# A change to a kernel

A Trainium2 kernel in raw Bass for eight cores. Each change is traced through the code before it is run; then its result is given, and at the end why.

## The inputs

From the reference program:

~~~python
D_MODEL = 1024
BATCH = 4
SEQ = 8192
DEPTH = 1
ATT_HEADS = 8
ATT_KV_HEADS = 2
ATT_HEAD_DIM = 64
WINDOW = 128
ATT_BLOCK = 128
RET_HEADS = 4
RET_QK_DIM = 64
RET_V_DIM = 128
RET_CHUNK = 128
ROT_BASE = 10000.0
ATT_WIDTH = ATT_HEADS * ATT_HEAD_DIM
ATT_KV_WIDTH = ATT_KV_HEADS * ATT_HEAD_DIM
RET_QK_WIDTH = RET_HEADS * RET_QK_DIM
RET_WIDTH = RET_HEADS * RET_V_DIM
MIX_WIDTH = ATT_WIDTH + RET_WIDTH
IN_SPLITS = (ATT_WIDTH, ATT_KV_WIDTH, ATT_KV_WIDTH, ATT_WIDTH,
             RET_QK_WIDTH, RET_QK_WIDTH, RET_WIDTH, RET_WIDTH)
IN_WIDTH = sum(IN_SPLITS)
RMS_EPS = 1e-6
GN_EPS = 1e-6
NEG_INF = -1e30
kernel_name = "hymba_swa_sink_retention_hybrid"
def setup_inputs(seed: int = 0) -> dict:
    key = jax.random.key(seed)
    ks = jax.random.split(key, 8)
    x = jax.random.normal(ks[0], (BATCH, SEQ, D_MODEL), jnp.float32)
    norm_g = 1.0 + 0.02 * jax.random.normal(ks[1], (DEPTH, D_MODEL), jnp.float32)
    w_in = jax.random.normal(ks[2], (DEPTH, D_MODEL, IN_WIDTH), jnp.float32) * D_MODEL ** -0.5
    att_sinks = 0.5 * jax.random.normal(ks[3], (DEPTH, ATT_HEADS), jnp.float32)
    ret_gn_g = 1.0 + 0.02 * jax.random.normal(ks[4], (DEPTH, RET_WIDTH), jnp.float32)
    w_out = jax.random.normal(ks[5], (DEPTH, MIX_WIDTH, D_MODEL), jnp.float32) * MIX_WIDTH ** -0.5
    final_g = 1.0 + 0.02 * jax.random.normal(ks[6], (D_MODEL,), jnp.float32)
    return {"x": x, "norm_g": norm_g, "w_in": w_in, "att_sinks": att_sinks,
            "ret_gn_g": ret_gn_g, "w_out": w_out, "final_g": final_g}
~~~

## The kernel

This version passes the check below. Parts that the changes do not touch are left out, as marked.

~~~python
import math
from contextlib import ExitStack
import numpy as np
import ml_dtypes
import concourse.bass as bass
import concourse.mybir as mybir
from concourse.bass_utils import run_bass_kernel_spmd
F32 = mybir.dt.float32
BF16 = mybir.dt.bfloat16
AF = mybir.ActivationFunctionType
ALU = mybir.AluOpType
AX = mybir.AxisListType
D = 1024
NCORES = 8
SEQ = 8192
HALF = SEQ // 2
CH = 128
RMS_EPS = 1e-6
GN_EPS = 1e-6
NEG = -30000.0
# ... lines 21 to 29 stand in the diff
    bin_us=0.5,
    bias={"dve": 1.5},
    bias_pre={},
# ... lines 33 to 38 stand in the diff
WA = 1280
WB = 1536
class Buf:
    __slots__ = ("name", "last_w", "readers", "excl", "owner")
    def __init__(self, name, excl=False):
        self.owner = None
        self.name = name
        self.last_w = None
        self.readers = []
        self.excl = excl
class Op:
    __slots__ = ("eng", "fn", "deps", "signals", "val", "queue", "inc", "wait_all", "idx", "cost", "t0", "t1",
                 "urg", "alts", "is_dma", "tag")
    def __init__(self, alts, queue, inc, wait_all, is_dma):
        self.alts = alts
        self.eng = next(iter(alts)) if len(alts) == 1 else None
        self.fn = alts[self.eng] if self.eng else None
# ... lines 56 to 63 left out
        self.cost = {}
# ... lines 65 to 67 left out
class Sched:
# ... lines 69 to 76 left out
    def add(self, eng, fn=None, reads=(), writes=(), dmaq=None, wait_all=False, cost=None):
        if isinstance(eng, str):
            alts = {eng: fn}
        elif isinstance(eng, dict):
            alts = dict(eng)
        else:
            alts = {e: fn for e in eng}
        if dmaq is None:
            op = Op(alts, None, 1, False, False)
        else:
            op = Op(alts, dmaq, 16, wait_all, True)
# ... lines 88 to 173 left out
    def schedule(self, window=40, lat=0.2, dma_lat=4.5, urgency=True, bin_us=0.5, bias=None, bias_pre=None):
# ... lines 175 to 204 left out
        while remaining:
# ... lines 206 to 237 left out
            _, e, op, st = best
# ... lines 239 to 275 left out
    def emit(self, nc, block, sems, final_waits):
        engmap = {"pe": block.tensor, "act": block.scalar, "dve": block.vector,
                  "pool": block.gpsimd, "sp": block.sync}
        for eng in self.ENGS:
            stream = self.streams[eng]
            def body(e, stream=stream, eng=eng):
# ... lines 282 to 290 left out
                if eng == "sp":
# ... lines 292 to 295 left out
def build_program(NP, NM, opts=None):
    NT = NP + NM
    opts = dict(DEFAULT_OPTS, **(opts or {}))
    nc = bass.Bass("TRN2", target_bir_lowering=False)
    S = Sched()
    es = ExitStack()
    def dram(name, shape, dt, kind="ExternalInput"):
        return nc.dram_tensor(name, list(shape), dt, kind=kind).ap()
    x_d = dram("x_all", [NT * CH, D], F32)
    tab_d = dram("tabs", [NT * CH, 512], F32)
    wa_d = dram("w_a", [D, WA], F32)
    wb_d = dram("w_b", [D, WB], F32)
# ... lines 308 to 318 stand in the diff
    def sb(name, shape, dt):
        return es.enter_context(nc.sbuf_tensor(name, list(shape), dt))
    Wa = sb("Wa", [128, 8, WA], BF16)
# ... lines 322 to 335 stand in the diff
    neghalf = sb("neghalf", [128, 8], F32)
    cst = sb("cst", [128, 8], F32)
    sinkmax = sb("sinkmax", [128, 1], F32)
    ones_bf = sb("ones_bf", [128, 128], BF16)
    sinks2 = sb("sinks2", [128, 8], F32)
    b_const = Buf("const")
    b_Wa_kv, b_Wa_rest, b_Wb, b_Wo = ([Buf(f"{n}{k}") for k in range(8)] for n in ("Wakv", "War", "Wb", "Wo"))
    b_Wa = b_Wa_kv + b_Wa_rest
    NST = 3
    wstage = [sb(f"wstage{i}", [128, max(WA, WB)], F32) for i in range(NST)]
    b_wstage = [Buf(f"wstage{i}") for i in range(NST)]
    def slots(name, n, shape, dt):
        return [sb(f"{name}{i}", shape, dt) for i in range(n)], [Buf(f"{name}{i}") for i in range(n)]
    NX = 7
    xs, b_xs = slots("xs", NX, [128, D], F32)
    NTB = 5
    tb, b_tb = slots("tb", NTB, [128, 512], F32)
    junk = sb("junk", [128, D], BF16)
    b_junk = Buf("junk")
    stat, b_stat = slots("stat", 4, [128, 4], F32)
    hh, b_hh = slots("hh", 2, [128, D], BF16)
# ... lines 357 to 371 stand in the diff
    b_PT = [[Buf(f"PT{i}_{u}") for u in range(2)] for i in range(2)]
    sqq, b_sqq = slots("sqq", 1, [128, 512], BF16)
    sqk, b_sqk = slots("sqk", 1, [128, 128], BF16)
    Mq, b_Mq = slots("Mq", 2, [128, 2], F32)
# ... lines 376 to 391 stand in the diff
    yy, b_yy = slots("yy", 2, [128, D], F32)
    stat2, b_stat2 = slots("stat2", 2, [128, 4], F32)
# ... lines 394 to 400 stand in the diff
        lst = pools[pool]
        i = lst[rr[pool] % len(lst)]
        rr[pool] += 1
        return banks[i], b_bank[i]
    def alloc_pair(pool):
        lst = pools[pool]
        rr[pool] += rr[pool] % 2
        i = lst[rr[pool] % len(lst)]
        rr[pool] += 2
        return ps_all[:, i * 512:(i + 2) * 512], [b_bank[i], b_bank[i + 1]]
    qnames = ["pe", "act", "dve", "pool", "const", "constB"]
# ... lines 412 to 415 left out
    def dma(eng_ap_out, eng_ap_in):
        return lambda e: e.dma_start(out=eng_ap_out, in_=eng_ap_in)
# ... lines 418 to 422 left out
    def cp(out, in_, engines=("act", "dve")):
        engines = _flt(engines)
        d = {}
        for en in engines:
            if en == "act":
                d[en] = lambda e: e.activation(out=out, in_=in_, func=AF.Copy)
            else:
                d[en] = lambda e: e.tensor_copy(out=out, in_=in_)
        return d
    def tt(out, in0, in1, op, engines=("dve", "pool")):
        engines = _flt(engines)
        return {en: (lambda e: e.tensor_tensor(out=out, in0=in0, in1=in1, op=op)) for en in engines}
    def scale_rows(out, in_, col, n, engines=("act", "dve", "pool")):
        engines = _flt(engines)
        d = {}
        for en in engines:
            if en == "act":
                d[en] = lambda e: e.activation(out=out, in_=in_, func=AF.Copy, scale=col)
            elif en == "dve":
                d[en] = lambda e: e.tensor_scalar(out=out, in0=in_, scalar1=col, scalar2=None, op0=ALU.mult)
# ... lines 443 to 452 stand in the diff
    def emit_late_consts():
        for t, d_ in consts_late:
            lc = S.add("sp", dma(t[:], d_[:, :]), writes=[Buf("c")], dmaq="constB", wait_all=True)
# ... lines 456 to 462 stand in the diff
    S.add("pool", lambda e: e.memset(cst[:, 1:2], -1.0), writes=[b_misc])
    S.add("pool", lambda e: e.memset(ones_bf[:], 1.0), writes=[b_misc])
    S.add("pool", lambda e: e.memset(cst[:, 2:3], -0.5 * ATT_SCALE), writes=[b_misc])
# ... lines 466 to 478 stand in the diff
    S.add("dve", lambda e: e.tensor_reduce(out=sinkmax[:], in_=sinks[:], axis=AX.X, op=ALU.max),
          reads=[b_const], writes=[b_misc])
# ... lines 481 to 489 stand in the diff
        si = cast_rr[0] % NST
        cast_rr[0] += 1
# ... lines 492 to 507 stand in the diff
        sx = c % NX
        S.add("sp", dma(xs[sx][:], x_d[c * CH:(c + 1) * CH, :]), writes=[b_xs[sx]], dmaq=f"xl{sx}")
        S.add("sp", dma(tb[c % NTB][:], tab_d[c * CH:(c + 1) * CH, :]), writes=[b_tb[c % NTB]], dmaq=f"tl{c % NTB}")
    def st_front(c):
        sx, st = c % NX, c % 4
        S.add("act", lambda e: e.activation(out=hh[c % 2][:], in_=xs[sx][:], func=AF.Square,
                                            accum_out=stat[st][:, 0:1]),
              reads=[b_xs[sx]], writes=[b_hh[c % 2], b_stat[st]])
        S.add("dve", lambda e: e.tensor_scalar(out=stat[st][:, 1:2], in0=stat[st][:, 0:1], scalar1=1.0 / D,
                                               scalar2=RMS_EPS, op0=ALU.mult, op1=ALU.add),
              reads=[b_stat[st]], writes=[b_stat[st]])
        S.add("pool", lambda e: e.tensor_tensor(out=stat[st][:, 2:3], in0=stat[st][:, 1:2],
                                                in1=neghalf[:, 0:1], op=ALU.pow),
              reads=[b_stat[st], b_misc], writes=[b_stat[st]])
        S.add(scale_rows(hh[c % 2][:], xs[sx][:], stat[st][:, 2:3], D,
                         engines=(opts["hscale_main"] if is_main(c) else opts["hscale_pre"])),
              reads=[b_xs[sx], b_stat[st]], writes=[b_hh[c % 2]])
    def st_T(c):
        bank, bb = alloc("A")
        pb = bank.bitcast(BF16)
        for kb in range(8):
            S.add("pe", lambda e, kb=kb: e.transpose(pb[:, kb * 128:(kb + 1) * 128],
                                                     hh[c % 2][:, kb * 128:(kb + 1) * 128], ident_bf[:]),
                  reads=[b_hh[c % 2], b_const], writes=[bb])
        S.add(cp(hT[c % 2][:], pb[:, 0:1024]), reads=[bb], writes=[b_hT[c % 2]])
    def mm_tok(bank, bb, c0, W, b_W, w0, n, c):
        for kb in range(8):
            S.add("pe", lambda e, kb=kb: e.matmul(bank[:, c0:c0 + n], lhsT=hT[c % 2][:, kb * 128:(kb + 1) * 128],
                                                  rhs=W[:, kb, w0:w0 + n], start=(kb == 0), stop=(kb == 7)),
                  reads=[b_hT[c % 2]] + b_W, writes=[bb])
    def mm_feat(bank, bb, c0, W, b_W, w0, c):
        for kb in range(8):
            S.add("pe", lambda e, kb=kb: e.matmul(bank[:, c0:c0 + 128], lhsT=W[:, kb, w0:w0 + 128],
                                                  rhs=hT[c % 2][:, kb * 128:(kb + 1) * 128],
                                                  start=(kb == 0), stop=(kb == 7)),
# ... lines 543 to 551 stand in the diff
        s2, t3, q3 = c % 2, c % NTB, c % 3
        if nqk == 2:
            src = bank[:, 0:512].rearrange("p (g t i) -> p g t i", g=8, t=2)
            cC = tb[t3][:, 0:256].rearrange("p (g i) -> p g i", g=8)
            cS = tb[t3][:, 256:512].rearrange("p (g i) -> p g i", g=8)
# ... lines 557 to 565 left out
        o = qk[q3][:, w0:w0 + wd].rearrange("p (g t i) -> p g t i", g=ng, t=2)
        S.add("dve", lambda e: e.tensor_tensor(out=u, in0=src, in1=cC.unsqueeze(2).to_broadcast([128, ng, 2, 32]),
                                               op=ALU.mult),
              reads=[bb, b_tb[t3]], writes=[b_rotu[0]])
        S.add("dve", lambda e: e.tensor_tensor(out=w, in0=src, in1=cS.unsqueeze(2).to_broadcast([128, ng, 2, 32]),
                                               op=ALU.mult),
              reads=[bb, b_tb[t3]], writes=[b_rotw[0]])
        S.add(tt(o[:, :, 0, :], u[:, :, 0, :], w[:, :, 1, :], ALU.subtract),
              reads=[b_rotu[0], b_rotw[0]], writes=[b_qk[q3]])
        S.add(tt(o[:, :, 1, :], w[:, :, 0, :], u[:, :, 1, :], ALU.add),
              reads=[b_rotu[0], b_rotw[0]], writes=[b_qk[q3]])
    def ev_rv(c, bank, bb, c0=0):
        S.add(cp(rv[c % 3][:], bank[:, c0:c0 + 512]), reads=[bb], writes=[b_rv[c % 3]])
# ... lines 579 to 595 stand in the diff
    def shift_chain(c):
        s2 = c % 2
        T_ = tmpc[s2]
        S.add("dve", lambda e: e.tensor_tensor(out=T_[:, 0:1], in0=Mk[c % 3][:, 0:1], in1=Mk[(c - 1) % 3][:, 0:1],
                                               op=ALU.max),
              reads=[b_Mk[c % 3], b_Mk[(c - 1) % 3]], writes=[b_tmpc[s2]])
        S.add("dve", lambda e: e.tensor_tensor(out=T_[:, 2:3], in0=T_[:, 0:1], in1=Mq[s2][:, 0:1], op=ALU.add),
              reads=[b_tmpc[s2], b_Mq[s2]], writes=[b_tmpc[s2]])
        S.add("dve", lambda e: e.tensor_scalar(out=negC[s2][:, 0:1], in0=T_[:, 2:3], scalar1=cst[:, 2:3],
                                               scalar2=negsinkmax[:], op0=ALU.mult, op1=ALU.min),
              reads=[b_tmpc[s2], b_misc], writes=[b_negC[s2]])
        S.add("act", lambda e: e.activation(out=esk[s2][:], in_=sinks2[:], func=AF.Exp, bias=negC[s2][:, 0:1],
                                            scale=1.0),
              reads=[b_const, b_misc, b_negC[s2]], writes=[b_esk[s2]])
    def st_P_prefix(c):
        bank, bb = alloc("A")
        mm_tok(bank, bb, 0, Wa, b_Wa, A_RK, 256, c)
        ev_rot(c, bank, bb, 1)
        bank, bb = alloc("A")
        mm_tok(bank, bb, 0, Wa, b_Wa, A_RV, 512, c)
        ev_rv(c, bank, bb)
        if c == NP - 1:
            bank, bb = alloc("A")
            mm_feat(bank, bb, 0, Wa, b_Wa, A_AK, c)
# ... lines 620 to 623 left out
    def st_P_main(c, part):
        s2 = c % 2
        if part == 1:
# ... lines 627 to 641 left out
            mm_tok(bank, bb, 0, Wa, b_Wa, A_RV, 512, c)
# ... lines 643 to 645 left out
        for gi, w0 in ((0, B_AZ), (1, B_RZ)):
            bank, bb = alloc("A")
            mm_tok(bank, bb, 0, Wb, b_Wb, w0, 512, c)
            S.add("act", lambda e, bank=bank, gi=gi: e.activation(out=gate[s2][:, gi * 512:(gi + 1) * 512],
                                                                  in_=bank[:, 0:512], func=AF.Tanh, scale=0.5),
                  reads=[bb], writes=[b_gate[s2]])
            S.add("dve", lambda e, bank=bank, gi=gi: e.scalar_tensor_tensor(
                out=gate[s2][:, gi * 512:(gi + 1) * 512], in0=gate[s2][:, gi * 512:(gi + 1) * 512], scalar=1.0,
                in1=bank[:, 0:512], op0=ALU.add, op1=ALU.mult),
                reads=[bb, b_gate[s2]], writes=[b_gate[s2]])
# ... lines 656 to 660 left out
    def st_R(c):
        s2 = c % 2
        bank, bb = alloc("A")
        pb = bank.bitcast(BF16)
        for j in range(4):
# ... lines 666 to 676 stand in the diff
        sk_cur, sk_prev = c % NKV, (c - 1) % NKV
# ... lines 678 to 798 stand in the diff
        pb = bank.bitcast(BF16)
        for kb in range(8):
            S.add("pe", lambda e, kb=kb: e.transpose(pb[:, kb * 128:(kb + 1) * 128],
                                                     mix[s2][:, kb * 128:(kb + 1) * 128], ident_bf[:]),
                  reads=[b_mix[s2], b_const], writes=[bb])
        S.add(cp(mixT[s2][:], pb[:, 0:1024]), reads=[bb], writes=[b_mixT[s2]])
    def st_O(c):
        s2, sx = c % 2, c % NX
        m = c - NP
        for half in range(2):
            bank, bb = alloc("A")
            for kb in range(8):
                S.add("pe", lambda e, kb=kb, bank=bank, half=half: e.matmul(
                    bank[:, 0:512], lhsT=mixT[s2][:, kb * 128:(kb + 1) * 128],
                    rhs=Wo[:, kb, half * 512:(half + 1) * 512], start=(kb == 0), stop=(kb == 7)),
                    reads=[b_mixT[s2]] + b_Wo, writes=[bb])
# ... lines 815 to 819 left out
        S.add("act", lambda e: e.activation(out=junk[:], in_=yy[s2][:], func=AF.Square, accum_out=st[:, 0:1]),
              reads=[b_yy[s2]], writes=[b_junk, b_stat2[s2]])
        S.add("dve", lambda e: e.tensor_scalar(out=st[:, 1:2], in0=st[:, 0:1], scalar1=1.0 / D, scalar2=RMS_EPS,
# ... lines 823 to 830 left out
    def run_stage(name, c):
# ... lines 832 to 834 left out
        S.cur_tag = name + ('' if main else '_pre')
        S.cur_chunk = c
# ... lines 837 to 850 left out
        elif name == "KV":
            st_KV(c)
        elif not main:
            return
        elif name == "R":
            st_R(c)
        elif name == "SC":
            st_SC(c)
        elif name == "scT":
            st_scT(c)
        elif name == "PV":
            st_PV(c)
        elif name == "OR":
            st_OR(c)
        elif name == "M":
            st_M(c)
        elif name == "O":
            st_O(c)
    order = opts["order"]
    t_first = -4 - opts["pre_lead"]
    for t in range(t_first, NT + 3):
        if t == t_first + 2:
# ... lines 873 to 879 stand in the diff
                    load_weight(*pending_w.pop(0))
        for name, off in order:
            if name in ("load", "front"):
                cp_ = t - off + opts["pre_lead"]
                if 0 <= cp_ < NP:
# ... lines 885 to 891 left out
        S.schedule(window=opts["window"], urgency=opts["urgency"], bin_us=opts["bin_us"], bias=opts["bias"], bias_pre=opts["bias_pre"])
# ... lines 893 to 895 left out
    es.close()
    return nc
def _perm_ret_qk():
    idx = []
    for h in range(4):
        base = h * 64
        idx += [base + 2 * i for i in range(32)] + [base + 2 * i + 1 for i in range(32)]
    return np.array(idx)
def _const_tables(pos0_list, first_half):
    theta = (1.0 / (10000.0 ** np.linspace(0.0, 1.0, 32, dtype=np.float32))).astype(np.float32)
# ... lines 906 to 912 stand in the diff
        ang = pos[:, None] * theta[None, :]
        c, s = np.cos(ang).astype(np.float64), np.sin(ang).astype(np.float64)
        tabs[n, :, 0] = c[:, None, :] * dq[:, :, None]
        tabs[n, :, 1] = c[:, None, :] * dk[:, :, None]
        tabs[n, :, 2] = s[:, None, :] * dq[:, :, None]
        tabs[n, :, 3] = s[:, None, :] * dk[:, :, None]
    return tabs.reshape(len(pos0_list) * 128, 512)
def _static_consts():
# ... lines 921 to 939 stand in the diff
    cuts = np.cumsum([512, 128, 128, 512, 256, 256, 512, 512])[:-1]
    aq, ak, av, az, rq, rk, rv, rz = np.split(w, cuts, axis=1)
    p = _perm_ret_qk()
    rq, rk = rq[:, p], rk[:, p]
    aqp = np.concatenate([np.concatenate([aq[:, j * 64:(j + 1) * 64], aq[:, (j + 4) * 64:(j + 5) * 64]], 1)
                          for j in range(4)], 1)
    wa = np.ascontiguousarray(np.concatenate([ak, av, rq, rk, rv], 1))
    wb = np.ascontiguousarray(np.concatenate([aqp, az, rz], 1))
    wo = np.ascontiguousarray(np.asarray(w_out, np.float32)[0])
    return wa, wb, wo
def _core_inputs(xb, first_half, NP, NM, pos_main0, shared):
    main = xb[pos_main0:pos_main0 + NM * CH]
    if first_half:
        pre = np.zeros((NP * CH, D), np.float32)
        pos_pre0 = 0
    else:
        pre = xb[pos_main0 - NP * CH:pos_main0]
# ... lines 957 to 963 stand in the diff
    d["masks"] = masks.astype(ml_dtypes.bfloat16)
    return d
def _shared(norm_g, w_in, att_sinks, ret_gn_g, w_out, final_g):
# ... lines 967 to 973 stand in the diff
_PROG = {}
def kernel(x, norm_g, w_in, att_sinks, ret_gn_g, w_out, final_g):
    x = np.asarray(x, np.float32)
    B = x.shape[0]
    NP = NM = HALF // CH
    shared = _shared(norm_g, w_in, att_sinks, ret_gn_g, w_out, final_g)
    in_maps = []
    for c in range(NCORES):
        b, half = c // 2, c % 2
        in_maps.append(_core_inputs(x[b], half == 0, NP, NM, half * HALF, shared))
# ... lines 984 to 986 left out
    out = np.empty((B, SEQ, D), np.float32)
# ... lines 988 to 991 left out
~~~

## The check

Each version is built for the chip and then run in the instruction-level simulator with its race detector on. The run must end, and the outputs must be finite and agree with the reference within bounds. A version can fail by a data race, a semaphore race, a deadlock, NaN or inf, wrong values, a read of memory that it has not written, or a refusal by the build. The simulator fills memory that was never written with NaN and refuses most reads of bytes that still belong to an earlier tile.

## Change 1, to the kernel above

~~~diff
--- before.py
+++ after.py
@@ -21,9 +21,9 @@
 ATT_SCALE = 64 ** -0.5
 SCHEDULE = True
 DEFAULT_OPTS = dict(
-    pools={"A": [0, 1, 2], "B": [3, 4, 5, 6]},
-    order=[("load", -4), ("M", 2), ("scT", 1), ("PV", 1), ("OR", 1), ("KV", 1), ("O", 2), ("R", 0), ("SC", 0),
-           ("T", -2), ("P", -1), ("P2", -1), ("front", -3)],
+    pools={"A": [0, 1, 2, 7], "B": [3, 4, 5, 6]},
+    order=[("load", -4), ("M", 2), ("PV", 1), ("OR", 1), ("KV", 1), ("O", 2), ("R", 0), ("SC", 0),
+           ("T", -2), ("P", -1), ("scT", 0), ("P2", -1), ("front", -3)],
     pre_lead=1,
     window=64,
     urgency=True,
@@ -33,6 +33,7 @@
     hscale_main=("act", "dve", "pool"),
     hscale_pre=("dve",),
     use_pool=False,
+    mask_pool=False,
 )
 A_AK, A_AV, A_RQ, A_RK, A_RV = 0, 128, 256, 512, 768
 B_AQ, B_AZ, B_RZ = 0, 512, 1024
@@ -308,11 +309,11 @@
     wo_d = dram("w_o", [D, D], F32)
     g_d = dram("g_col", [128, 8], F32)
     fg_d = dram("fg_rep", [128, D], F32)
-    gng_d = dram("gng_rep", [128, 512], F32)
+    gn_d = dram("gn_col", [128, 4], F32)
     snk_d = dram("sinks_rep", [128, 8], F32)
-    msk_d = dram("masks", [128, 512], BF16)
+    msk_d = dram("masks", [128, 3 * 512], BF16)
     cz_d = dram("causal01", [128, 512], F32)
-    cd_d = dram("cdtab", [128, 256], F32)
+    cd_d = dram("cdtab", [128, 2], F32)
     idb_d = dram("ident_bf", [128, 128], BF16)
     gs_d = dram("gsel", [128, 256], BF16)
     out_d = dram("out", [NM * CH, D], F32, kind="ExternalOutput")
@@ -322,14 +323,14 @@
     Wb = sb("Wb", [128, 8, WB], BF16)
     Wo = sb("Wo", [128, 8, D], BF16)
     g_col = sb("g_col_s", [128, 8], F32)
-    gngh = sb("gngh", [128, 512], F32)
+    vmean = sb("vmean", [128, 4], F32)
     fg_rep = sb("fg_rep_s", [128, D], F32)
-    gng_rep = sb("gng_rep_s", [128, 512], F32)
+    gn_col = sb("gn_col_s", [128, 8], F32)
     sinks = sb("sinks_s", [128, 8], F32)
     negsinkmax = sb("negsinkmax", [128, 1], F32)
-    masks = sb("masks_s", [128, 512], BF16)
+    masks = sb("masks_s", [128, 3 * 512], BF16)
     causal = sb("causal_s", [128, 512], F32)
-    cdtab = sb("cdtab_s", [128, 256], F32)
+    cdtab = sb("cdtab_s", [128, 2], F32)
     ident_bf = sb("ident_bf_s", [128, 128], BF16)
     gsel = sb("gsel_s", [128, 256], BF16)
     chalf = sb("chalf", [128, 8], F32)
@@ -357,15 +358,12 @@
     hT, b_hT = slots("hT", 2, [128, D], BF16)
     aqT, b_aqT = slots("aqT", 2, [128, 512], BF16)
     NKV = 4
-    kTa = [[sb(f"kTa{i}_{g}", [128, 128], BF16) for g in range(2)] for i in range(NKV)]
-    b_kTa = [Buf(f"kTa{i}") for i in range(NKV)]
+    kTa, b_kTa = slots("kTa", NKV, [128, 128], BF16)
     Vaug, b_Vaug = slots("Vaug", NKV, [128, 2, 65], BF16)
     rotu, b_rotu = slots("rotu", 1, [128, 512], F32)
     rotw, b_rotw = slots("rotw", 1, [128, 512], F32)
     qk, b_qk = slots("qk", 3, [128, 512], BF16)
-    qT, b_qT = slots("qT", 2, [128, 2, 128], BF16)
-    kTp = [[sb(f"kTp{i}_{r}", [128, 2, 128], BF16) for r in range(2)] for i in range(2)]
-    b_kTp = [Buf(f"kTp{i}") for i in range(2)]
+    qkT, b_qkT = slots("qkT", 2, [128, 4, 128], BF16)
     rv, b_rv = slots("rv", 3, [128, 512], BF16)
     gate, b_gate = slots("gate", 2, [128, 1024], F32)
     PT = [[sb(f"PT{i}_{u}", [128, 1024], BF16) for u in range(2)] for i in range(2)]
@@ -376,16 +374,15 @@
     Mk, b_Mk = slots("Mk", 3, [128, 2], F32)
     tmpc, b_tmpc = slots("tmpc", 2, [128, 8], F32)
     negC, b_negC = slots("negC", 2, [128, 2], F32)
-    orsb, b_orsb = slots("orsb", 1, [128, 512], F32)
+    osq, b_osq = slots("osq", 1, [128, 512], F32)
     esk, b_esk = slots("esk", 2, [128, 8], F32)
     scD, b_scD = slots("scD", 2, [128, 512], BF16)
     Sst = sb("Sst", [128, 2, 128], F32)
     b_S = Buf("S")
-    Sbfp = [[sb(f"Sbfp{i}_{r}", [128, 2, 128], BF16) for r in range(2)] for i in range(2)]
-    b_Sbfp = [Buf(f"Sbfp{i}") for i in range(2)]
+    Sbf, b_Sbf = slots("Sbfp", 2, [128, 2, 128], BF16)
     den, b_den = slots("den", 2, [128, 16], F32)
     tmpa, b_tmpa = slots("tmpa", 1, [128, 512], F32)
-    gns, b_gns = slots("gns", 2, [128, 48], F32)
+    gns, b_gns = slots("gns", 2, [128, 12], F32)
     gg, b_gg = slots("gg", 1, [128, 512], F32)
     mix, b_mix = slots("mix", 2, [128, D], BF16)
     mixT, b_mixT = slots("mixT", 2, [128, D], BF16)
@@ -394,7 +391,6 @@
     ps_all = es.enter_context(nc.psum_tensor("ps", [128, 8 * 512], F32))
     banks = [ps_all[:, i * 512:(i + 1) * 512] for i in range(8)]
     b_bank = [Buf(f"bank{i}", excl=True) for i in range(8)]
-    b_smallA, b_smallB = Buf("smallA", excl=True), Buf("smallB", excl=True)
     pools = {k: list(v) for k, v in opts["pools"].items()}
     rr = {"A": 0, "B": 0}
     def alloc(pool):
@@ -443,10 +439,10 @@
             else:
                 d[en] = lambda e: e.tensor_tensor(out=out, in0=in_, in1=col.to_broadcast([128, n]), op=ALU.mult)
         return d
-    consts = [(ident_bf, idb_d), (g_col, g_d), (sinks, snk_d), (cdtab, cd_d)]
-    consts_late = [(masks, msk_d), (causal, cz_d), (gng_rep, gng_d), (fg_rep, fg_d), (gsel, gs_d)]
+    consts = [(ident_bf, idb_d), (g_col, g_d), (gn_col[:, 0:4], gn_d), (sinks, snk_d), (cdtab, cd_d)]
+    consts_late = [(masks, msk_d), (causal, cz_d), (fg_rep, fg_d), (gsel, gs_d)]
     for t, d_ in consts:
-        last_const = S.add("sp", dma(t[:], d_[:, :]), writes=[Buf("c")], dmaq="const", wait_all=True)
+        last_const = S.add("sp", dma(t[:, :], d_[:, :]), writes=[Buf("c")], dmaq="const", wait_all=True)
     b_const.last_w = last_const
     last_const.signals = True
     b_constB = Buf("constB")
@@ -456,7 +452,7 @@
         b_constB.last_w = lc
         lc.signals = True
     b_misc = Buf("misc")
-    b_gngh = Buf("misc_gngh")
+    b_gnc, b_vmean = Buf("misc_gnc"), Buf("misc_vmean")
     S.add("pool", lambda e: e.memset(neghalf[:], -0.5), writes=[b_misc])
     S.add("pool", lambda e: e.memset(chalf[:], 0.5), writes=[b_misc])
     S.add("pool", lambda e: e.memset(cst[:, 0:1], -ATT_SCALE), writes=[b_misc])
@@ -466,13 +462,7 @@
     def memset_all(t, val, buf, eng="pool"):
         S.add(eng, lambda e, t=t, val=val: e.memset(t[:], val), writes=[buf])
     for i in range(NKV):
-        for g in range(2):
-            memset_all(kTa[i][g], 0.0, b_kTa[i])
         memset_all(Vaug[i], 2.0, b_Vaug[i])
-    for i in range(2):
-        for r in range(2):
-            memset_all(kTp[i][r], 0.0, b_kTp[i])
-            memset_all(Sbfp[i][r], 0.0, b_Sbfp[i])
     memset_all(Sst, 0.0, b_S)
     S.add("dve", lambda e: e.tensor_scalar(out=sinks2[:], in0=sinks[:], scalar1=math.log(2.0), scalar2=None, op0=ALU.add),
           reads=[b_const], writes=[b_misc])
@@ -481,9 +471,8 @@
     S.add("dve", lambda e: e.tensor_scalar(out=negsinkmax[:], in0=sinkmax[:], scalar1=-1.0, scalar2=None,
                                            op0=ALU.mult),
           reads=[b_misc], writes=[b_misc])
-    def emit_gngh():
-        S.add("dve", lambda e: e.tensor_scalar(out=gngh[:], in0=gng_rep[:], scalar1=0.5, scalar2=None, op0=ALU.mult),
-              reads=[b_constB], writes=[b_gngh])
+    S.add("dve", lambda e: e.tensor_scalar(out=gn_col[:, 4:8], in0=gn_col[:, 0:4], scalar1=0.5, scalar2=None, op0=ALU.mult),
+          reads=[b_const], writes=[b_gnc])
     cast_rr = [0]
     def load_weight(dst, b_dst, src_d, c0, c1, kb, scaled):
         width = c1 - c0
@@ -492,16 +481,33 @@
         st_t, b_st = wstage[si], b_wstage[si]
         S.add("sp", lambda e: e.dma_start(out=st_t[:, 0:width], in_=src_d[kb * 128:(kb + 1) * 128, c0:c1]),
               writes=[b_st], dmaq=f"ws{si}")
-        if scaled:
+        if scaled == "v":
+            k_w = A_RV - c0
+            S.add(scale_rows(dst[:, kb, c0:A_RV], st_t[:, 0:k_w], g_col[:, kb:kb + 1], k_w),
+                  reads=[b_st, b_const], writes=[b_dst[kb]])
+            v = st_t[:, k_w:width].rearrange("p (h e) -> p h e", h=4)
+            S.add("dve", lambda e: e.tensor_reduce(out=vmean[:], in_=v, axis=AX.X, op=ALU.add),
+                  reads=[b_st], writes=[b_vmean])
+            S.add("dve", lambda e: e.tensor_scalar(out=vmean[:], in0=vmean[:], scalar1=g_col[:, kb:kb + 1],
+                                                   scalar2=1.0 / 128, op0=ALU.mult, op1=ALU.mult),
+                  reads=[b_vmean, b_const], writes=[b_vmean])
+            S.add("dve", lambda e: e.scalar_tensor_tensor(
+                out=dst[:, kb, A_RV:c1].rearrange("p (h e) -> p h e", h=4), in0=v, scalar=g_col[:, kb:kb + 1],
+                in1=vmean[:].unsqueeze(2).to_broadcast([128, 4, 128]), op0=ALU.mult, op1=ALU.subtract),
+                reads=[b_st, b_vmean, b_const], writes=[b_dst[kb]])
+            return
+        if scaled == "o" and kb >= 4:
+            alts = scale_rows(dst[:, kb, c0:c1], st_t[:, 0:width], gn_col[:, kb:kb + 1], width)
+        elif scaled is True:
             alts = scale_rows(dst[:, kb, c0:c1], st_t[:, 0:width], g_col[:, kb:kb + 1], width)
         else:
             alts = cp(dst[:, kb, c0:c1], st_t[:, 0:width], ("act", "dve", "pool"))
-        S.add(alts, reads=[b_st, b_const], writes=[b_dst[kb]])
+        S.add(alts, reads=[b_st, b_const, b_gnc], writes=[b_dst[kb]])
     def weight_tasks(dst, b_dst, src_d, c0, c1, scaled):
         return [(dst, b_dst, src_d, c0, c1, kb, scaled) for kb in range(8)]
-    early_w = weight_tasks(Wa, b_Wa_kv, wa_d, A_RK, WA, True)
+    early_w = weight_tasks(Wa, b_Wa_kv, wa_d, A_RK, WA, "v")
     pending_w = (weight_tasks(Wa, b_Wa_rest, wa_d, 0, A_RK, True) + weight_tasks(Wb, b_Wb, wb_d, 0, WB, True)
-                 + weight_tasks(Wo, b_Wo, wo_d, 0, D, False))
+                 + weight_tasks(Wo, b_Wo, wo_d, 0, D, "o"))
     def is_main(c):
         return c >= NP
     def st_load(c):
@@ -543,9 +549,7 @@
                   reads=[b_hT[c % 2]] + b_W, writes=[bb])
     def ev_kv(c, bank, bb):
         sk = c % NKV
-        for g in range(2):
-            S.add(cp(kTa[sk][g][g * 64:(g + 1) * 64, :], bank[g * 64:(g + 1) * 64, 0:128]),
-                  reads=[bb], writes=[b_kTa[sk]])
+        S.add(cp(kTa[sk][:], bank[:, 0:128]), reads=[bb], writes=[b_kTa[sk]])
         S.add(cp(Vaug[sk][:, :, 0:64], bank[:, 128:256].rearrange("p (g d) -> p g d", g=2)),
               reads=[bb], writes=[b_Vaug[sk]])
     def ev_rot(c, bank, bb, nqk):
@@ -579,17 +583,17 @@
     def norm_q(c, g):
         if g != 0:
             return
-        small = banks[7]
+        small, bb = alloc("A")
         S.add("pe", lambda e: e.matmul(small[:, 0:512], lhsT=ones_bf[:], rhs=sqq[0][:], start=True, stop=True),
-              reads=[b_sqq[0], b_misc], writes=[b_smallA])
+              reads=[b_sqq[0], b_misc], writes=[bb])
         S.add("dve", lambda e: e.tensor_reduce(out=Mq[c % 2][:, 0:1], in_=small[:, 0:512], axis=AX.X, op=ALU.max),
-              reads=[b_smallA], writes=[b_Mq[c % 2]])
+              reads=[bb], writes=[b_Mq[c % 2]])
     def norm_k(c):
-        small = banks[7]
+        small, bb = alloc("A")
         S.add("pe", lambda e: e.matmul(small[:, 0:128], lhsT=ones_bf[:], rhs=sqk[0][:], start=True, stop=True),
-              reads=[b_sqk[0], b_misc], writes=[b_smallA])
+              reads=[b_sqk[0], b_misc], writes=[bb])
         S.add("dve", lambda e: e.tensor_reduce(out=Mk[c % 3][:, 0:1], in_=small[:, 0:128], axis=AX.X, op=ALU.max),
-              reads=[b_smallA], writes=[b_Mk[c % 3]])
+              reads=[bb], writes=[b_Mk[c % 3]])
     def ev_sqk(c, bank, bb):
         S.add("act", lambda e: e.activation(out=sqk[0][:], in_=bank[:, 0:128], func=AF.Square),
               reads=[bb], writes=[b_sqk[0]])
@@ -666,11 +670,7 @@
             S.add("pe", lambda e, j=j: e.transpose(pb[:, j * 128:(j + 1) * 128], qk[c % 3][:, j * 128:(j + 1) * 128],
                                                    ident_bf[:]),
                   reads=[b_qk[c % 3], b_const], writes=[bb])
-        S.add(cp(qT[s2][:].rearrange("p a b -> p (a b)"), pb[:, 0:256]), reads=[bb], writes=[b_qT[s2]])
-        for r in range(2):
-            S.add(cp(kTp[s2][r][r * 64:(r + 1) * 64, :, :].rearrange("p a b -> p (a b)"),
-                     pb[r * 64:(r + 1) * 64, 256:512]),
-                  reads=[bb], writes=[b_kTp[s2]])
+        S.add(cp(qkT[s2][:].rearrange("p a b -> p (a b)"), pb[:, 0:512]), reads=[bb], writes=[b_qkT[s2]])
     def st_SC(c):
         s2 = c % 2
         m = c - NP
@@ -678,121 +678,103 @@
         for blk in range(2):
             bank, bb = alloc_pair("B")
             sk = sk_prev if blk == 0 else sk_cur
-            first = m == 0 and blk == 0
+            mk = masks[:, 1024:1536] if blk else (masks[:, 0:512] if m == 0 else masks[:, 512:1024])
             for g in range(2):
-                if first:
-                    S.add("pe", lambda e, bank=bank, g=g: e.matmul(bank[:, g * 512:(g + 1) * 512], lhsT=ident_bf[:],
-                                                                   rhs=masks[:], start=True, stop=False),
-                          reads=[b_const, b_constB], writes=[bb[g]])
-                S.add("pe", lambda e, bank=bank, sk=sk, g=g, first=first: e.matmul(
-                    bank[:, g * 512:(g + 1) * 512], lhsT=kTa[sk][g][:], rhs=aqT[s2][:], start=(not first), stop=True),
+                S.add("pe", lambda e, bank=bank, mk=mk, g=g: e.matmul(
+                    bank[:, g * 512:(g + 1) * 512], lhsT=ident_bf[:], rhs=mk, start=True, stop=False),
+                    reads=[b_const, b_constB], writes=[bb[g]])
+            for g in range(2):
+                S.add("pe", lambda e, bank=bank, sk=sk, g=g: e.matmul(
+                    bank[:, g * 512:(g + 1) * 512], lhsT=kTa[sk][g * 64:(g + 1) * 64, :],
+                    rhs=aqT[s2][g * 64:(g + 1) * 64, :], start=False, stop=True),
                     reads=[b_kTa[sk], b_aqT[s2]], writes=[bb[g]])
             S.add("act", lambda e, blk=blk, bank=bank: e.activation(out=PT[s2][blk][:], in_=bank, func=AF.Exp,
                                                                     bias=negC[s2][:, 0:1], scale=ATT_SCALE),
                   reads=bb + [b_negC[s2]], writes=[b_PT[s2][blk]])
-            if first:
-                continue
-            sgn, op = (1, ALU.is_gt) if blk == 0 else (-1, ALU.is_ge)
-            S.add("pool", lambda e, blk=blk, sgn=sgn, op=op: e.affine_select(
-                out=PT[s2][blk][:], in_=PT[s2][blk][:], pattern=[[0, 8], [-sgn, 128]], compare_op=op, fill=0.0, base=0,
-                channel_multiplier=sgn), reads=[b_PT[s2][blk]], writes=[b_PT[s2][blk]], cost={"pool": 1.3})
     def st_scT(c):
         s2 = c % 2
-        bank, bb = alloc("B")
-        for h in range(4):
-            j, r = h // 2, h % 2
-            S.add("pe", lambda e, h=h, j=j, r=r: e.matmul(bank[:, h * 128:(h + 1) * 128], lhsT=kTp[s2][r][:, j, :],
-                                                          rhs=qT[s2][:, j, :], start=True, stop=True),
-                  reads=[b_kTp[s2], b_qT[s2]], writes=[bb])
-        S.add("dve", lambda e: e.tensor_tensor(out=scD[s2][:], in0=bank[:, 0:512], in1=causal[:], op=ALU.mult),
-              reads=[bb, b_constB], writes=[b_scD[s2]])
+        bks = [alloc("A"), alloc("A")]
+        for j in range(2):
+            for r in range(2):
+                S.add("pe", lambda e, j=j, r=r: e.matmul(
+                    bks[r][0][:, j * 128:(j + 1) * 128], lhsT=qkT[s2][r * 64:(r + 1) * 64, 2 + j, :],
+                    rhs=qkT[s2][r * 64:(r + 1) * 64, j, :], start=True, stop=True),
+                    reads=[b_qkT[s2]], writes=[bks[r][1]])
+        for r in range(2):
+            S.add("dve", lambda e, r=r: e.tensor_tensor(out=scD[s2][:, r * 256:(r + 1) * 256], in0=bks[r][0][:, 0:256],
+                                                        in1=causal[:, r * 256:(r + 1) * 256], op=ALU.mult),
+                  reads=[bks[r][1], b_constB], writes=[b_scD[s2]])
     def st_PV(c):
         s2 = c % 2
         sk_cur, sk_prev = c % NKV, (c - 1) % NKV
-        pvb = []
+        pair, bb = alloc_pair("B")
         for g in range(2):
-            bank, bb = alloc("B")
             for j in range(4):
                 for blk in range(2):
                     sk = sk_prev if blk == 0 else sk_cur
-                    S.add("pe", lambda e, bank=bank, j=j, blk=blk, sk=sk, g=g: e.matmul(
-                        bank[:, j * 65:(j + 1) * 65], lhsT=PT[s2][blk][:, g * 512 + j * 128:g * 512 + (j + 1) * 128], rhs=Vaug[sk][:, g, :],
+                    S.add("pe", lambda e, j=j, blk=blk, sk=sk, g=g: e.matmul(
+                        pair[:, g * 512 + j * 65:g * 512 + (j + 1) * 65],
+                        lhsT=PT[s2][blk][:, g * 512 + j * 128:g * 512 + (j + 1) * 128], rhs=Vaug[sk][:, g, :],
                         start=(blk == 0), stop=(blk == 1)),
-                        reads=[b_PT[s2][blk], b_Vaug[sk]], writes=[bb])
-            pvb.append((bank, bb))
-        for g, (bank, bb) in enumerate(pvb):
-            v = bank[:, 0:260].rearrange("p (j d) -> p j d", j=4)
-            S.add("dve", lambda e, g=g, v=v: e.tensor_tensor(out=den[s2][:, g * 4:(g + 1) * 4], in0=v[:, :, 64],
-                                                            in1=esk[s2][:, g * 4:(g + 1) * 4], op=ALU.add),
-                  reads=[bb, b_esk[s2]], writes=[b_den[s2]])
+                        reads=[b_PT[s2][blk], b_Vaug[sk]], writes=[bb[g]])
+        v = pair.rearrange("p (g x) -> p g x", g=2)[:, :, 0:260].rearrange("p g (j d) -> p g j d", j=4)
+        dn = den[s2][:].rearrange("p (t g j) -> p t g j", t=2, g=2)
+        S.add("dve", lambda e: e.tensor_tensor(out=dn[:, 0], in0=v[:, :, :, 64],
+                                               in1=esk[s2][:].rearrange("p (g j) -> p g j", g=2), op=ALU.add),
+              reads=bb + [b_esk[s2]], writes=[b_den[s2]])
         S.add("dve", lambda e: e.reciprocal(out=den[s2][:, 8:16], in_=den[s2][:, 0:8]),
               reads=[b_den[s2]], writes=[b_den[s2]])
-        for g, (bank, bb) in enumerate(pvb):
-            v = bank[:, 0:260].rearrange("p (j d) -> p j d", j=4)
-            S.add("dve", lambda e, g=g, v=v: e.tensor_tensor(
-                out=tmpa[0][:, g * 256:(g + 1) * 256].rearrange("p (j d) -> p j d", j=4), in0=v[:, :, 0:64],
-                in1=den[s2][:, 8 + g * 4:8 + (g + 1) * 4].unsqueeze(2).to_broadcast([128, 4, 64]), op=ALU.mult),
-                reads=[bb, b_den[s2]], writes=[b_tmpa[0]])
-        S.add(tt(mix[s2][:, 0:512], tmpa[0][:], gate[s2][:, 0:512], ALU.mult),
-              reads=[b_tmpa[0], b_gate[s2]], writes=[b_mix[s2]])
+        ga = gate[s2][:, 0:512].rearrange("p (h d) -> p h d", h=8)
+        S.add(tt(ga, ga, den[s2][:, 8:16].unsqueeze(2).to_broadcast([128, 8, 64]), ALU.mult),
+              reads=[b_den[s2], b_gate[s2]], writes=[b_gate[s2]])
+        S.add("dve", lambda e: e.tensor_tensor(
+            out=mix[s2][:, 0:512].rearrange("p (g j d) -> p g j d", g=2, j=4), in0=v[:, :, :, 0:64],
+            in1=gate[s2][:, 0:512].rearrange("p (g j d) -> p g j d", g=2, j=4), op=ALU.mult),
+            reads=bb + [b_gate[s2]], writes=[b_mix[s2]])
     def st_KV(c):
-        s2 = c % 2
         sn = (c + 1) % 2
         bank, bb = alloc("B")
         for j in range(2):
-            S.add("pe", lambda e, j=j: e.matmul(bank[:, j * 256:(j + 1) * 256],
-                                                lhsT=qk[c % 3][:, 256 + j * 128:256 + (j + 1) * 128],
-                                                rhs=rv[c % 3][:, j * 256:(j + 1) * 256], start=True, stop=True),
-                  reads=[b_qk[c % 3], b_rv[c % 3]], writes=[bb])
-        kv = bank[:, 0:512].rearrange("p (j x) -> p j x", j=2)
-        for r in range(2):
-            S.add("dve", lambda e, r=r: e.tensor_tensor(out=Sst[r * 64:(r + 1) * 64, :, :],
-                                                        in0=Sst[r * 64:(r + 1) * 64, :, :],
-                                                        in1=kv[r * 64:(r + 1) * 64, :, r * 128:(r + 1) * 128],
-                                                        op=ALU.add),
-                  reads=[bb, b_S], writes=[b_S])
-        S.add(tt(Sst[:].rearrange("p a b -> p (a b)"), Sst[:].rearrange("p a b -> p (a b)"), cdtab[:], ALU.mult),
-              reads=[b_S, b_const], writes=[b_S])
+            for r in range(2):
+                h = j * 2 + r
+                S.add("pe", lambda e, j=j, r=r, h=h: e.matmul(
+                    bank[r * 64:(r + 1) * 64, j * 128:(j + 1) * 128],
+                    lhsT=qk[c % 3][:, 256 + h * 64:256 + (h + 1) * 64], rhs=rv[c % 3][:, h * 128:(h + 1) * 128],
+                    start=True, stop=True),
+                    reads=[b_qk[c % 3], b_rv[c % 3]], writes=[bb])
+        for j in range(2):
+            S.add("dve", lambda e, j=j: e.scalar_tensor_tensor(
+                out=Sst[:, j, :], in0=Sst[:, j, :], scalar=cdtab[:, j:j + 1], in1=bank[:, j * 128:(j + 1) * 128],
+                op0=ALU.mult, op1=ALU.add), reads=[bb, b_S, b_const], writes=[b_S])
         if is_main(c) or c == NP - 1:
-            for r in range(2):
-                S.add(cp(Sbfp[sn][r][r * 64:(r + 1) * 64, :, :], Sst[r * 64:(r + 1) * 64, :, :], ("act", "dve", "pool")),
-                      reads=[b_S], writes=[b_Sbfp[sn]])
+            S.add(cp(Sbf[sn][:], Sst[:], ("act", "dve", "pool")), reads=[b_S], writes=[b_Sbf[sn]])
     def st_OR(c):
         s2 = c % 2
         bank, bb = alloc("B")
         for h in range(4):
             j, r = h // 2, h % 2
-            S.add("pe", lambda e, h=h: e.matmul(bank[:, h * 128:(h + 1) * 128], lhsT=scD[s2][:, h * 128:(h + 1) * 128],
-                                                rhs=rv[c % 3][:, h * 128:(h + 1) * 128], start=True, stop=False),
-                  reads=[b_scD[s2], b_rv[c % 3]], writes=[bb])
-            S.add("pe", lambda e, h=h, j=j, r=r: e.matmul(bank[:, h * 128:(h + 1) * 128], lhsT=qT[s2][:, j, :],
-                                                          rhs=Sbfp[s2][r][:, j, :], start=False, stop=True),
-                  reads=[b_qT[s2], b_Sbfp[s2]], writes=[bb])
+            S.add("pe", lambda e, h=h, j=j, r=r: e.matmul(
+                bank[:, h * 128:(h + 1) * 128], lhsT=scD[s2][:, (r * 2 + j) * 128:(r * 2 + j + 1) * 128],
+                rhs=rv[c % 3][:, h * 128:(h + 1) * 128], start=True, stop=False),
+                reads=[b_scD[s2], b_rv[c % 3]], writes=[bb])
+            S.add("pe", lambda e, h=h, j=j, r=r: e.matmul(
+                bank[:, h * 128:(h + 1) * 128], lhsT=qkT[s2][r * 64:(r + 1) * 64, j, :],
+                rhs=Sbf[s2][r * 64:(r + 1) * 64, j, :], start=False, stop=True),
+                reads=[b_qkT[s2], b_Sbf[s2]], writes=[bb])
         G = gns[s2]
-        S.add(cp(orsb[0][:], bank[:, 0:512]), reads=[bb], writes=[b_orsb[0]])
-        ov = orsb[0][:].rearrange("p (h e) -> p h e", h=4)
-        for h in range(4):
-            S.add("dve", lambda e, h=h: e.bn_stats(out=G[:, h * 6:(h + 1) * 6], in_=orsb[0][:, h * 128:(h + 1) * 128]),
-                  reads=[b_orsb[0]], writes=[b_gns[s2]], cost={"dve": 0.2})
-        for h in range(4):
-            S.add("dve", lambda e, h=h: e.bn_aggr(out=G[:, 24 + 2 * h:26 + 2 * h], in_=G[:, h * 6:(h + 1) * 6]),
-                  reads=[b_gns[s2]], writes=[b_gns[s2]], cost={"dve": 0.15})
-        S.add("dve", lambda e: e.tensor_scalar(out=G[:, 32:36],
-                                               in0=G[:, 24:32].rearrange("p (h t) -> p h t", t=2)[:, :, 1],
-                                               scalar1=GN_EPS, scalar2=None, op0=ALU.add),
+        S.add("act", lambda e: e.activation(out=osq[0][:], in_=bank, func=AF.Square), reads=[bb], writes=[b_osq[0]])
+        S.add("dve", lambda e: e.tensor_reduce(out=G[:, 0:4], in_=osq[0][:].rearrange("p (h e) -> p h e", h=4),
+                                               axis=AX.X, op=ALU.add), reads=[b_osq[0]], writes=[b_gns[s2]])
+        S.add("dve", lambda e: e.tensor_scalar(out=G[:, 4:8], in0=G[:, 0:4], scalar1=1.0 / 128, scalar2=GN_EPS,
+                                               op0=ALU.mult, op1=ALU.add),
               reads=[b_gns[s2]], writes=[b_gns[s2]])
-        S.add("pool", lambda e: e.tensor_tensor(out=G[:, 36:40], in0=G[:, 32:36], in1=neghalf[:, 0:4], op=ALU.pow),
+        S.add("pool", lambda e: e.tensor_tensor(out=G[:, 8:12], in0=G[:, 4:8], in1=neghalf[:, 0:4], op=ALU.pow),
               reads=[b_gns[s2], b_misc], writes=[b_gns[s2]])
-        S.add(tt(gg[0][:], gate[s2][:, 512:1024], gngh[:], ALU.mult),
-              reads=[b_gate[s2], b_gngh], writes=[b_gg[0]])
-        S.add(tt(gg[0][:].rearrange("p (h e) -> p h e", h=4), gg[0][:].rearrange("p (h e) -> p h e", h=4),
-                 G[:, 36:40].unsqueeze(2).to_broadcast([128, 4, 128]), ALU.mult),
-              reads=[b_gg[0], b_gns[s2]], writes=[b_gg[0]])
-        for h in range(4):
-            S.add("dve", lambda e, h=h: e.scalar_tensor_tensor(
-                out=mix[s2][:, 512 + h * 128:512 + (h + 1) * 128], in0=orsb[0][:, h * 128:(h + 1) * 128],
-                scalar=G[:, 24 + 2 * h:25 + 2 * h], in1=gg[0][:, h * 128:(h + 1) * 128], op0=ALU.subtract, op1=ALU.mult),
-                reads=[b_orsb[0], b_gns[s2], b_gg[0]], writes=[b_mix[s2]])
+        S.add("dve", lambda e: e.tensor_tensor(out=gg[0][:], in0=bank, in1=gate[s2][:, 512:1024], op=ALU.mult),
+              reads=[bb, b_gate[s2]], writes=[b_gg[0]])
+        S.add(tt(mix[s2][:, 512:1024].rearrange("p (h e) -> p h e", h=4), gg[0][:].rearrange("p (h e) -> p h e", h=4),
+                 G[:, 8:12].unsqueeze(2).to_broadcast([128, 4, 128]), ALU.mult),
+              reads=[b_gg[0], b_gns[s2]], writes=[b_mix[s2]])
     def st_M(c):
         s2 = c % 2
         bank, bb = alloc("A")
@@ -873,7 +855,6 @@
             for task in early_w:
                 load_weight(*task)
             emit_late_consts()
-            emit_gngh()
         if t >= 0 and pending_w:
             for _ in range(max(1, -(-24 // max(1, NP - 1)))):
                 if pending_w:
@@ -906,7 +887,7 @@
     gam = 1.0 - 2.0 ** (-5.0 - np.arange(4, dtype=np.float64))
     i = np.arange(128, dtype=np.float64)
     dq = gam[None, :] ** (i[:, None] + 1.0)
-    dk = gam[None, :] ** (-(i[:, None] + 1.0)) / 8.0
+    dk = gam[None, :] ** (127.0 - i[:, None]) / 8.0
     tabs = np.zeros((len(pos0_list), 128, 4, 4, 32), np.float32)
     for n, p0 in enumerate(pos0_list):
         pos = (p0 + np.arange(128)).astype(np.float32)
@@ -921,19 +902,21 @@
     j = np.arange(128)[:, None]
     i = np.arange(128)[None, :]
     mp = np.where(j > i, 0.0, NEG).astype(np.float32)
+    mc = np.where(j <= i, 0.0, NEG).astype(np.float32)
     mp0 = np.full((128, 128), NEG, np.float32)
     t4 = lambda a: np.tile(a, (1, 4))
-    causal = t4(np.where(j <= i, 1.0, 0.0).astype(np.float32))
     gam = 1.0 - 2.0 ** (-5.0 - np.arange(4, dtype=np.float64))
     cd = gam ** 128.0
-    cdtab = np.zeros((128, 2, 128), np.float32)
+    causal = np.concatenate([np.where(j <= i, 1.0 / cd[2 * jj + r], 0.0) for r in range(2) for jj in range(2)],
+                            1).astype(np.float32)
+    cdtab = np.zeros((128, 2), np.float32)
     for r in range(2):
         for jj in range(2):
-            cdtab[r * 64:(r + 1) * 64, jj, :] = cd[2 * jj + r]
+            cdtab[r * 64:(r + 1) * 64, jj] = cd[2 * jj + r]
     gsel = np.zeros((128, 2, 128), np.float32)
     gsel[0:64, 0, :] = 1.0
     gsel[64:128, 1, :] = 1.0
-    return dict(mp0=t4(mp0), mp=t4(mp), causal=causal, cdtab=cdtab.reshape(128, 256),
+    return dict(mp0=t4(mp0), mp=t4(mp), mc=t4(mc), causal=causal, cdtab=cdtab,
                 ident=np.eye(128, dtype=np.float32), gsel=gsel.reshape(128, 256))
 def _prep_weights(w_in, w_out):
     w = np.asarray(w_in, np.float32)[0]
@@ -957,7 +940,7 @@
         pos_pre0 = pos_main0 - NP * CH
     pos0 = [pos_pre0 + n * CH for n in range(NP)] + [pos_main0 + n * CH for n in range(NM)]
     sc = shared["sc"]
-    masks = sc["mp0"] if first_half else sc["mp"]
+    masks = np.concatenate([sc["mp0"] if first_half else sc["mp"], sc["mp"], sc["mc"]], 1)
     d = dict(shared["common"])
     d["x_all"] = np.ascontiguousarray(np.concatenate([pre, main], 0), dtype=np.float32)
     d["tabs"] = _const_tables(pos0, first_half)
@@ -967,7 +950,7 @@
     sc = _static_consts()
     wa, wb, wo = _prep_weights(w_in, w_out)
     rep = lambda v: np.ascontiguousarray(np.broadcast_to(np.asarray(v, np.float32).reshape(1, -1), (128, np.asarray(v).size)))
-    common = dict(w_a=wa, w_b=wb, w_o=wo, g_col=np.ascontiguousarray(np.asarray(norm_g, np.float32).reshape(8, 128).T), fg_rep=rep(final_g), gng_rep=rep(ret_gn_g),
+    common = dict(w_a=wa, w_b=wb, w_o=wo, g_col=np.ascontiguousarray(np.asarray(norm_g, np.float32).reshape(8, 128).T), fg_rep=rep(final_g), gn_col=np.ascontiguousarray(np.asarray(ret_gn_g, np.float32).reshape(4, 128).T),
                   sinks_rep=rep(att_sinks), causal01=sc["causal"], cdtab=sc["cdtab"],
                   ident_bf=sc["ident"].astype(ml_dtypes.bfloat16), gsel=sc["gsel"].astype(ml_dtypes.bfloat16))
     return dict(sc=sc, common=common)
~~~

### Trace

1. The hunks in order.
- Options: pool A becomes banks [0, 1, 2, 7]; `scT` moves to offset 0, listed after `P`; `mask_pool` is added.
- DRAM and SBUF: `gn_col` [128, 8], `vmean` [128, 4], `masks` 1536 wide, `cdtab` [128, 2]; `kTa` one tile per slot; `qkT` replaces `qT`/`kTp`; `Sbf` replaces `Sbfp`; `osq` replaces `orsb`; `gns` 12 wide.
- `b_smallA`, `b_smallB`, `emit_gngh` and the zero memsets of `kTa`, `kTp` and `Sbfp` go; `gn_col[:, 0:4]` joins queue `const`.
- `load_weight` gains modes "v" and "o".
- `ev_kv`, `st_R`: one full copy each. `norm_q`, `norm_k`: `alloc("A")`.
- `st_SC`: mask matmul plus K=64 matmuls; `affine_select` goes.
- `st_scT`, `st_PV`, `st_KV`, `st_OR` are rewritten.
- Host: `dk`, `causal`, `cdtab`, `mc`, `masks`, `gn_col`.

2. Decay algebra. Old: `dk` = γ^-(j+1)/8, S ← (S + kv)·γ^128. New `dk` = γ^(127-j)/8 = old·γ^128. The update `Sst*cdtab + bank` gives γ^128·S + γ^128·kv_old, the same value. Scores are γ^128 too large, and `causal` carries `1.0 / cd[2*jj + r]` in block r·2+jj. `st_scT` puts head 2j+r in `scD` column block r·2+j, and `st_OR` reads `(r * 2 + j) * 128` with h = 2j+r. `cdtab[r*64:(r+1)*64, jj]` matches `Sst[:, j, :]`, whose partitions r·64.. hold head 2j+r. The indices agree; the largest factor is 1/0.96875^128 ≈ 58.

3. Group norm. Mode "v": c0 = 512, `k_w` = 256, width 768, so `v` is 4 × 128. It writes g·v − g·mean(v) per head, so `rv` and the output have zero mean up to bf16 rounding, and Σo²/128 is the variance. Mode "o": `gn_col[:, kb]` for kb = 4..7 is 0.5·gain of `Wo` rows 512 + (kb−4)·128 + p, which is `reshape(4, 128).T[p, kb-4]`. `gn_col[:, 4:8]` is written under `b_gnc`, added before any `load_weight`, and read under `reads=[b_st, b_const, b_gnc]`. `vmean` is written first by `tensor_reduce` under `b_vmean`. Closed.

4. Removed memsets. `kTa[sk][:]`, `qkT[s2]` and `Sbf[sn][:]` are written whole by one copy. `Sbf[0]`, read at c = 32, is written by `st_KV(31)` through `c == NP - 1` (sn = 0). `kTa[31 % 4]` comes from the prefix branch; its `ev_kv` call lies in omitted lines 620 to 623. No zero padding is read any more.

5. Program order. `R(c)`, `SC(c)` and `scT(c)` are all added at t = c, `R` first. `OR(c)` at t = c+1 reads `scD[c%2]` and `qkT[c%2]`; their next writers come at t = c+2. `PV(c)` scales `gate[s2][:, 0:512]` in place at t = c+1, before `P2(c+2)` rewrites that slot later in the same trip; `b_gate` is in both `reads` and `writes`.

6. Can a rotating bank be handed out while live? Pool B per trip: `PV` pair (3,4), `OR` 5, `KV` 6, `SC` pairs (3,4), (5,6); eight steps, so each trip repeats. First main trip t = 32: `KV` has run for c = 0..31, rr = 32, so `SC` takes (3,4), (5,6). In pool A, `norm_q`/`norm_k` take the next bank, and a wrap onto the caller's bank needs four allocations while it is live. The calling lines (in 620 to 623, 643 to 645 and 656 to 660) are left out. Bank 7 now has the single name `b_bank[7]`.

7. `st_SC` accumulation. Each bank gets `start=True` from the mask matmul over 128 partitions × 512 columns, then `start=False` adds scores. Window: `mp` keeps j > i, `mc` keeps j ≤ i, as the removed `affine_select` did. NEG·`ATT_SCALE` = −3750, so Exp gives 0. The score matmuls use row groups 0 and 64 and write different banks `bb[0]`, `bb[1]`. Each follows a full-array matmul on its bank; that mixed pairing is taken up in step 10.

8. `st_scT`. Order (j,r) = (0,0), (0,1), (1,0), (1,1). r = 0 goes to `bks[0]`, r = 1 to `bks[1]`, so each row tile has its own bank. `lhsT` and `rhs` both start at r·64. Each `start=True` group is one matmul, so cleared bits harm nothing. The two multiplies read columns 0:256, all written.

9. `st_KV` and `st_PV`. `st_KV` outputs start at partitions 0 and 64 with M = 64, K = 128: column tiles. The Trainium skill, PSUM — Partial Sum Buffer, allows different column tiles in one bank on disjoint partitions. The four matmuls cover 128 partitions × columns 0:256, which the DVE reads; its SBUF inputs `Sst`, `cdtab` start at partition 0. In `st_PV`, each group writes 65 columns at g·512 + j·65, ending at 260 inside its bank; blk 0 and 1 are adjacent, so no second `start=True` falls inside a group. `v[:, :, :, 64]` steps 512 elements across banks within a 4096-wide row of `ps_all`. One PSUM input per DVE op. The ops built with `tt` in `st_PV` and `st_OR` read only SBUF (`gate`, `den`, `gg`, `G`).

10. `st_OR`, one bank. The eight matmuls run: full(h0), rows 0–63(h0), full(h1), rows 64–127(h1), full(h2), rows 0–63, full(h3), rows 64–127. Do two row tiles write bank 5 together? The same skill page says different row tiles cannot access one bank at the same time, that software must synchronise them, and that it measured this for row tiles of one tiling mode. Here rows 0–63(h0) and rows 64–127(h1) have a K = 128 matmul between them, which uses all row groups. The Trainium skill, TensorE: Matmul & The Clock Gate, states that matmuls start and end in program order. All eight declare `writes=[bb]`, and their stream order should hold; the list scheduler cannot remove the full one. Whether a full-array write next to a half-array write counts as a conflict, the Trainium skill does not say. Whether `Sched.add` puts a semaphore between same-engine writes lies in omitted lines 88 to 173. The risk stays open, not shown as a fault.

11. `st_OR` tail. h's group: `start=True` then `start=False` on the same 128 columns, adjacent. ACT `Square` and DVE `tensor_tensor` both read `bank` under `bb`, an `excl=True` buffer; its handling is in the omitted lines. `G[:, 0:4]`, `[4:8]`, `[8:12]` are written in turn before use.

12. Semaphores and space. Queue `const` has five DMAs, `constB` four, both `wait_all=True`; values come from the scheduler. SBUF: `masks` +2 KiB; `gngh`, `gng_rep` −4 KiB; `kTa` −1 KiB; it shrinks.

13. Weighing. No fault certain on every schedule appears: algebra, indices and first writes agree. The riskiest new access is the K = 64 matmul of `st_OR` into a shared bank, separated from the other row tile by the full `scD` matmul and ordered by `writes=[bb]`; a reported bank conflict there is the first alternative, a precision miss from the centred bf16 weights the second. The version is expected to pass.

Verdict before the run: it passes the check (chance of passing: 66 in 100).

### Result

The version failed with a data race.

~~~text
PsumBankConflict: PSUM bank conflict (core 0): PE WRITE(ps) and the earlier PE WRITE(ps) both use PSUM bank 5, partitions 0-31, and nothing orders them: the earlier instruction is PE instruction #1135 and engine PE is only synchronized with PE instructions through #1100. PSUM collision: two Tensor Engine matmuls from different row tiles (stationary operands at SBUF partitions 0 and 64, tiling mode 64x128) write the same PSUM bank quadrant (partitions 0-127 and 0-127) without ordering. The PE array runs different row tiles of one tiling mode concurrently; on trn2 this is NRT error 1004 (PSUM_COLLISION) at 4 or more fp32 columns per matmul and silently wrong sums at 1-2 columns.
Prior Instruction I-1378 :  PE Matmult out=[dt.float32@ps_set+2560:[[4096, 128], [1, 128]]] in=[dt.bfloat16@Sbfp0_set:[[256, 64], [1, 128]], dt.bfloat16@qkT0_set:[[512, 64], [1, 128]]] start_tensor_calc=False stop_tensor_calc=True tile_size=(64, 128) tile_position=(0, 0)  update:S[pe]++1
Current Instruction I-1380 :  PE Matmult out=[dt.float32@ps_set+2688:[[4096, 128], [1, 128]]] in=[dt.bfloat16@Sbfp0_set+16384:[[256, 64], [1, 128]], dt.bfloat16@qkT0_set+32768:[[512, 64], [1, 128]]] start_tensor_calc=False stop_tensor_calc=True tile_size=(64, 128) tile_position=(64, 0)  update:S[pe]++1
~~~

## Trying a fix

Step 10 found this pair and left it open. Offsets 2560 and 2688 are heads 0 and 1 in bank 5; the checker does not count a full `scD` matmul between them as ordering. `st_OR` must separate row tiles by bank, as `st_scT` does.

~~~diff
--- before.py
+++ after.py
@@ -751,17 +751,23 @@
     def st_OR(c):
         s2 = c % 2
-        bank, bb = alloc("B")
+        bks = [alloc("B"), alloc("B")]
         for h in range(4):
             j, r = h // 2, h % 2
             S.add("pe", lambda e, h=h, j=j, r=r: e.matmul(
-                bank[:, h * 128:(h + 1) * 128], lhsT=scD[s2][:, (r * 2 + j) * 128:(r * 2 + j + 1) * 128],
+                bks[r][0][:, j * 128:(j + 1) * 128], lhsT=scD[s2][:, (r * 2 + j) * 128:(r * 2 + j + 1) * 128],
                 rhs=rv[c % 3][:, h * 128:(h + 1) * 128], start=True, stop=False),
-                reads=[b_scD[s2], b_rv[c % 3]], writes=[bb])
+                reads=[b_scD[s2], b_rv[c % 3]], writes=[bks[r][1]])
             S.add("pe", lambda e, h=h, j=j, r=r: e.matmul(
-                bank[:, h * 128:(h + 1) * 128], lhsT=qkT[s2][r * 64:(r + 1) * 64, j, :],
+                bks[r][0][:, j * 128:(j + 1) * 128], lhsT=qkT[s2][r * 64:(r + 1) * 64, j, :],
                 rhs=Sbf[s2][r * 64:(r + 1) * 64, j, :], start=False, stop=True),
-                reads=[b_qkT[s2], b_Sbf[s2]], writes=[bb])
+                reads=[b_qkT[s2], b_Sbf[s2]], writes=[bks[r][1]])
         G = gns[s2]
-        S.add("act", lambda e: e.activation(out=osq[0][:], in_=bank, func=AF.Square), reads=[bb], writes=[b_osq[0]])
+        ov = [bks[r][0][:, 0:256].rearrange("p (j e) -> p j e", j=2) for r in range(2)]
+        oq = osq[0][:].rearrange("p (j r e) -> p j r e", j=2, r=2)
+        og = gg[0][:].rearrange("p (j r e) -> p j r e", j=2, r=2)
+        gr = gate[s2][:, 512:1024].rearrange("p (j r e) -> p j r e", j=2, r=2)
+        for r in range(2):
+            S.add("act", lambda e, r=r: e.activation(out=oq[:, :, r, :], in_=ov[r], func=AF.Square),
+                  reads=[bks[r][1]], writes=[b_osq[0]])
         S.add("dve", lambda e: e.tensor_reduce(out=G[:, 0:4], in_=osq[0][:].rearrange("p (h e) -> p h e", h=4),
                                                axis=AX.X, op=ALU.add), reads=[b_osq[0]], writes=[b_gns[s2]])
@@ -771,6 +777,7 @@
         S.add("pool", lambda e: e.tensor_tensor(out=G[:, 8:12], in0=G[:, 4:8], in1=neghalf[:, 0:4], op=ALU.pow),
               reads=[b_gns[s2], b_misc], writes=[b_gns[s2]])
-        S.add("dve", lambda e: e.tensor_tensor(out=gg[0][:], in0=bank, in1=gate[s2][:, 512:1024], op=ALU.mult),
-              reads=[bb, b_gate[s2]], writes=[b_gg[0]])
+        for r in range(2):
+            S.add("dve", lambda e, r=r: e.tensor_tensor(out=og[:, :, r, :], in0=ov[r], in1=gr[:, :, r, :], op=ALU.mult),
+                  reads=[bks[r][1], b_gate[s2]], writes=[b_gg[0]])
         S.add(tt(mix[s2][:, 512:1024].rearrange("p (h e) -> p h e", h=4), gg[0][:].rearrange("p (h e) -> p h e", h=4),
                  G[:, 8:12].unsqueeze(2).to_broadcast([128, 4, 128]), ALU.mult),
~~~

Heads 0 and 2 now fill one bank, heads 1 and 3 another, so no bank takes both row tiles within `st_OR`. Reuse waits for the ACT and DVE readers. The strided views restore head order in `osq` and `gg`. Pool B takes ten steps per trip, and each stage drains its banks itself; SBUF is unchanged. The remaining risk is a later fault that the first one hid, such as a tolerance miss. Chance of passing: 82 in 100.

The patched version passed the check.

The run confirms that one bank per row tile in `st_OR` ends the conflict and that the outputs agree; the patched version was not run on a chip. This cures the fault and keeps every part of the change. `st_OR` now holds two of pool B's four banks instead of one and reads them with two `Square` and two multiply instructions. `st_SC` and `st_scT` already separate their row tiles, so no other printed place needs mending. The try's "must" is stricter than the rule: a semaphore wait between the two writes would also keep the row tiles apart. That reuse of a bank waits for its ACT and DVE readers rests on how `Sched.add` treats `reads` and `writes`, in lines that are left out; the passing run agrees with it.

## Why change 1 failed

The rule is on the Trainium skill's page PSUM — Partial Sum Buffer: different row tiles may not write one bank at the same time, and software must keep them apart. Queue order does not do that, and the checker did not count the full `scD` matmul as ordering. Before the change, the zero-padded `Sbfp[s2][r]` kept these matmuls at K = 128, so `st_OR` had no row tiles.

The trace in hindsight. Step 10 named the right pair, and step 6's count of bank 5 holds. Step 10 then ended with "The risk stays open, not shown as a fault", and step 13 called the access "separated from the other row tile by the full `scD` matmul and ordered by `writes=[bb]`". That was assumed. Stream order is not synchronisation, and the TensorE page cited for program order also shows row tiles running concurrently. No printed line put a wait between the two writes. Apart from the fault, step 2's "Scores are γ^128 too large" has the direction wrong: the scores carry the factor γ^128, which is below 1, and `1.0 / cd` in `causal` scales them back up. The algebra of that step holds.

The printed code showed the contrast: `st_SC` and `st_scT` give each row tile its own bank, and `st_OR` alone shares one. Step 4's "No zero padding is read any more" is true, but the step did not add that the padding had kept these matmuls at K = 128.

The second alternative, a precision miss from centred weights, did not occur: the patched version still takes the variance from `Square` with no mean subtracted, and its outputs were within bounds.

To carry over. When a change makes matmuls with K below 128 whose operands start at different partitions, as the K = 64 slices at partitions 0 and 64 do here, list the PSUM bank and the 32-partition quadrants that each row tile writes. Two row tiles of one tiling mode on the same bank and quadrant need separate banks or quadrants, or a wait or an explicit drain between the writes; program order, or a full-array matmul in between, did not satisfy the checker.
